# A change to a kernel

A Trainium2 kernel in raw Bass. Each change is traced through the code before it is run; then its result is given, and at the end why.

## The inputs

From the reference program:

~~~python
D_MODEL = 1024
BATCH = 1
SEQ = 1024
DEPTH = 1
CHUNK = 64
Q_BLOCK = 128
MEM_LEN = 256
EPS = 1e-6
MLA_HEADS = 4
MLA_Q_RANK = 256
MLA_KV_RANK = 128
MLA_NOPE = 64
MLA_ROPE = 32
MLA_V = 128
ROPE_THETA = 10000.0
FOX_HEADS = 4
FOX_DIM = 64
CHK_HEADS = 4
CHK_DIM = 64
CHK_LEFT = 8
BAND = (CHK_LEFT + 1) * CHUNK
REL_MAX = 128
REL_SIZE = (CHUNK - 1) + REL_MAX + 1
A_WIDTH = MLA_HEADS * MLA_V
B_WIDTH = FOX_HEADS * FOX_DIM
C_WIDTH = CHK_HEADS * CHK_DIM
MIX_WIDTH = A_WIDTH + B_WIDTH + C_WIDTH
IN_SIZES = (MLA_Q_RANK, MLA_KV_RANK, MLA_ROPE,
            B_WIDTH, B_WIDTH, B_WIDTH, FOX_HEADS,
            C_WIDTH, C_WIDTH, C_WIDTH)
IN_WIDTH = sum(IN_SIZES)
IN_SPLIT_POINTS = tuple(int(v) for v in np.cumsum(IN_SIZES)[:-1])
CROSS_HEADS = 4
CROSS_DIM = 128
CROSS_WIDTH = CROSS_HEADS * CROSS_DIM
FFN_HIDDEN = ((-(-(8 * D_MODEL) // 3) + 255) // 256) * 256
DEPTH_2 = 2
N_A = DEPTH_2 // 2
N_B = DEPTH_2 - N_A
EXPAND = 2
A_WIDTH_2 = EXPAND * D_MODEL
def setup_inputs(seed=0):
    out = dict(first_inputs(seed))
    for name, value in second_inputs(seed + 1).items():
        if name != "x":
            out[name + "_2"] = value
    return out
def setup_inputs(seed=0):
    import zlib
    import numpy as np
    out = dict(_drawn_inputs(seed))
    spreads = {}
    factors = {'norm_cross': 8.0,
     'norm_mem': 8.0,
     'norm_g_2': 4.283,
     'ada_b_2': 3.867,
     'a_scale_2': 3.146,
     'kv_norm_g_2': 8.0,
     'kv_ada_b_2': 8.0,
     'b_sinks_2': 50.548,
     'rel_bias_2': 3.385}
    for name, (base, spread) in spreads.items():
        noise = np.random.default_rng([zlib.crc32(name.encode()), seed]).standard_normal(out[name].shape)
        drawn = base * np.exp(spread * noise) if base else spread * noise
        out[name] = jnp.asarray(drawn.astype(out[name].dtype))
    for name, factor in factors.items():
        out[name] = (out[name] * factor).astype(out[name].dtype)
    return out
~~~

## The kernel

This version passes the check below. Parts that the changes do not touch are left out, as marked.

~~~python
from contextlib import ExitStack
import numpy as np
import concourse.bass as bass
from concourse import mybir
F32 = mybir.dt.float32
F32R = mybir.dt.float32r
BF16 = mybir.dt.bfloat16
ALU = mybir.AluOpType
ACT = mybir.ActivationFunctionType
AX = mybir.AxisListType
P = 128
D = 1024
T = 1024
NK = D // P
HALF = 512
QT = T // P
# ... lines 17 to 21 left out
HD = 64
# ... lines 23 to 29 left out
SWA_HEADS = 16
# ... lines 31 to 59 left out
C_ID, C_ONE, C_CNT, C_EPS = 0, P, 2 * P, 2 * P + 64
# ... lines 61 to 63 left out
def build(nc, dram, out):
    ctx = ExitStack()
    with ctx:
# ... lines 67 to 77 left out
        sink_row = sb("sink_row", [P, SWA_HEADS])
# ... lines 79 to 81 left out
        cact = sb("cact", [P, 8])
# ... lines 83 to 87 left out
        ident, ones = cf[:, C_ID:C_ID + P], cf[:, C_ONE:C_ONE + P]
# ... lines 89 to 98 left out
        h_hi, h_lo = sb("h_hi", [P, NK, T], F32R), sb("h_lo", [P, NK, T], F32R)
        mraw, kv_hi, kv_lo = shared([("mraw", [P, 6, T], F32), ("kv_hi", [P, T], F32R), ("kv_lo", [P, T], F32R)])
        swa_bias, p3, pt3 = shared([("swa_bias", [P, SWA_HEADS, 2 * P], F32), ("p3", [P, 4, 2 * P], F32),
# ... lines 102 to 129 left out
        (swa_q, swa_z, swa_k, swa_v, osb3, gtmp) = shared([
            ("swa_q", [P, NK, T], F32), ("swa_z", [P, NK, T], F32), ("swa_k", [P, 2, T], F32),
# ... lines 132 to 135 left out
        ps = ctx.enter_context(nc.psum_tensor("ps", [P, 8 * HALF], F32))
        def bank(b, n=HALF, at=0):
            return ps[:, b * HALF + at:b * HALF + at + n]
        def pair(p):
            return ps[:, 2 * p * HALF:2 * (p + 1) * HALF]
        chk_vec_d = nc.dram_tensor("chk_vec_d", [HEADS, P, CHK_VEC], F32, kind="Internal").ap()
        swa_vec_d = nc.dram_tensor("swa_vec_d", [SWA_HEADS, P, SWA_VEC], F32, kind="Internal").ap()
# ... lines 143 to 146 left out
        strip_done = [sem(f"strip_done{q}") for q in range(2)]
# ... lines 148 to 174 left out
        kv_k, kv_vt, kv_turned, kv_v, bin_q, bin_z = (sem(n) for n in (
            "kv_k", "kv_vt", "kv_turned", "kv_v", "bin_q", "bin_z"))
# ... lines 177 to 180 left out
        def need(eng, semaphore, value):
            if not isinstance(value, int) or value > 0:
                eng.wait_ge(semaphore, value)
        def strip_split(eng, s, i=0, per=0):
            eng.wait_ge(split_ready[s % 2], s // 2 + 1 + (per // 2) * i)
        def strip_through(eng, s, i=0, per=0):
            eng.wait_ge(strip_done[s % 2], s // 2 + 1 + (per // 2) * i)
# ... lines 188 to 228 left out
        def norm_rstd_ready(eng, n):
            eng.wait_ge(n["sem"]["rstd"], n["done"] + 1)
        def split_plan(order, src, hi, lo, gain, shift=None, norm=None, tmp=None):
            p = dict(order=order, at={k: i for i, k in enumerate(order)}, src=src, hi=hi, lo=lo, gain=gain, shift=shift, norm=norm,
# ... lines 233 to 236 left out
        def split_high(act, p, k):
            i = p["at"][k]
            if p["norm"]:
                act.wait_ge(norm_scaled, p["scaled"] + i + 1)
                src = p["tmp"][:, i % 2, :]
                if p["shift"] is None:
                    ins = act.copy(p["hi"](k), src)
                else:
                    ins = act.activation(p["hi"](k), src, ACT.Identity, bias=p["shift"](k))
            else:
                ins = act.activation(p["hi"](k), p["src"](k), ACT.Copy, scale=p["gain"](k))
# ... lines 248 to 253 left out
        def split_low(dve, p, k):
            i = p["at"][k]
            dve.wait_ge(norm_hi, p["split"] + i + 1)
            hi = rows(p["hi"](k))
            if p["norm"]:
                dve.scalar_tensor_tensor(out=p["lo"](k), in0=p["tmp"][:, i % 2, :], scalar=p["shift"](k), in1=hi,
                                         op0=ALU.add, op1=ALU.subtract).then_inc(norm_lo, 1)
            else:
                dve.scalar_tensor_tensor(out=p["lo"](k), in0=p["src"](k), scalar=p["gain"](k), in1=hi,
# ... lines 263 to 269 left out
        def split_there(eng, p, k=None):
            eng.wait_ge(norm_lo, p["split"] + (len(p["order"]) if k is None else p["at"][k] + 1))
        x_tile = lambda k: xT[:, k, :]
        h_hi_tile, h_lo_tile = (lambda k: h_hi[:, k, :]), (lambda k: h_lo[:, k, :])
        in_order = list(range(NK))
# ... lines 275 to 297 left out
        sp_q = split_plan(in_order, x_tile, h_hi_tile, h_lo_tile, lambda k: gmod[:, 1, k:k + 1],
                          lambda k: adav[:, 24 + k:25 + k], n_kv, tmp5)
        def product(pe, acc, slot, pieces, width=T, before=None, free=None, start=True, stop=True):
            spans = [(a, min(a + HALF, width)) for a in range(0, width, HALF)]
            for j, (w, hi, lo) in enumerate(pieces):
                if before:
                    before(j)
                first, last = start and j == 0, stop and j == len(pieces) - 1
                w_hi, w_lo = split_hi[:, slot, w, :], split_lo[:, slot, w, :]
                for a, b in spans:
                    pe.matmul(acc[:, a:b], w_hi, hi[:, a:b], start=first, stop=False)
                    pe.matmul(acc[:, a:b], w_hi, lo[:, a:b], start=False, stop=False)
                for a, b in spans:
                    mm = pe.matmul(acc[:, a:b], w_lo, hi[:, a:b], start=False, stop=last)
                if free and j < len(pieces) - 1:
                    mm.then_inc(free, 1)
            return mm
        def product_values(pe, accs, slot, kk, hi, lo, first, last):
            w_hi = split_hi[:, slot, 4 * kk:4 * kk + 4, :].rearrange("p a n -> p (a n)")
            w_lo = split_lo[:, slot, 4 * kk:4 * kk + 4, :].rearrange("p a n -> p (a n)")
            for t, acc in enumerate(accs):
                tok = slice(t * P, (t + 1) * P)
                pe.matmul(acc, hi[:, tok], w_hi, start=first, stop=False)
                pe.matmul(acc, hi[:, tok], w_lo, start=False, stop=False)
                mm = pe.matmul(acc, lo[:, tok], w_hi, start=False, stop=last)
            return mm
        def h_pieces(order=range(NK)):
            return [(k, h_hi[:, k, :], h_lo[:, k, :]) for k in order]
        all_h = h_pieces()
        def as_split(pe, p):
            return lambda j: split_there(pe, p, p["order"][j])
        def attention_plan(name, units, per_group, ahead, probs, pt, finish):
# ... lines 330 to 339 left out
            a["slot"], a["before"], ends, at = {}, {}, [], 0
            for u, unit in enumerate(units):
# ... lines 342 to 345 left out
                a["before"][u] = gone[-1] if gone else None
# ... lines 347 to 367 left out
        def batch_copied(eng, a, b):
            kind, n, _ = a["batches"][b]
            if kind == "group":
                eng.wait_ge(a["o_mid"], n)
            else:
                eng.wait_ge(a["copied_" + kind], n)
        def unit_scores(a, u):
            return bank(a["slot"][u], a["units"][u]["n"])
# ... lines 376 to 378 left out
        def attention_pe(pe, a, ready=None):
            units, per = a["units"], a["per"]
            def scores(u):
                unit, old = units[u], a["before"][u]
# ... lines 383 to 386 left out
                elif old is not None:
                    pe.wait_ge(a["max_ready"], old + 1)
                at = unit_scores(a, u)
                for group in unit["scores"]:
                    for j, (q, k, lo, hi) in enumerate(group):
                        mm = pe.matmul(at[:, lo:hi], q, k, start=j == 0, stop=j == len(group) - 1)
                mm.then_inc(a["scored"], 1)
            def turn(u):
                pe.wait_ge(a["exp_done"], u + 1)
                probs = unit_probs(a, u)
                for b, w, b0, nb in a["of_unit"][u]:
                    if b >= 2:
                        batch_copied(pe, a, b - 2)
                    for j in range(nb):
                        mm = pe.transpose(bank(4 + b % 2, P, j * P), probs[:, (b0 + j) * P:(b0 + j + 1) * P], ident)
                    mm.then_inc(a["turned"], 1)
            def weigh(u):
                unit, g = units[u], u // per
                o = bank(6 + g % 2, unit["dv"], (u % per) * unit["dv"])
# ... lines 406 to 414 left out
            def turn_group(g):
# ... lines 416 to 419 left out
                for j in range(4):
                    mm = pe.transpose(bank(4 + b % 2, P, j * P), src[:, j * P:(j + 1) * P], ident)
# ... lines 422 to 431 left out
        def attention_dve(dve, a, link):
            units, per = a["units"], a["per"]
            def maximum(u):
                unit, old = units[u], a["before"][u]
# ... lines 436 to 451 left out
            def copy(u):
                for b, w, b0, nb in a["of_unit"][u]:
                    if a["batches"][b][0] == "dve":
                        dve.wait_ge(a["turned"], w + 1)
                        need(dve, a["weighted"], w - 3)
                        dve.tensor_copy(a["pt"][:, w % 4, 0:nb * P], bank(4 + b % 2, nb * P)).then_inc(a["copied_dve"], 1)
# ... lines 458 to 470 left out
            def normalise(g):
# ... lines 472 to 475 left out
                o = bank(6 + g % 2, per * dv).rearrange("p (h d) -> p h d", d=dv)
# ... lines 477 to 481 left out
            def finish_group(g):
                f = a["finish"]
                src = bank(4 + a["of_group"][g] % 2)
                dve.wait_ge(a["o_turned"], g + 1)
                turned = src.rearrange("p (f q) -> p f q", q=P)
                if f["gate"] is None:
                    dve.wait_ge(a["o_hi"], g + 1)
                    dve.tensor_tensor(f["lo"](g), turned, rows(f["hi"](g)), ALU.subtract).then_inc(a["o_mid"], 1)
                else:
                    need(dve, a["o_lo"], g)
                    dve.tensor_tensor(gtmp[:, :].rearrange("p (f q) -> p f q", q=P), turned, f["gate"](g), ALU.mult)\
                       .then_inc(a["o_mid"], 1)
            def split_gated(g):
                f = a["finish"]
                dve.wait_ge(a["o_hi"], g + 1)
                dve.tensor_tensor(f["lo"](g), gtmp[:, :].rearrange("p (f q) -> p f q", q=P), rows(f["hi"](g)),
                                  ALU.subtract).then_inc(a["o_lo"], 1)
            gated_outputs = a["finish"] and a["finish"]["gate"] is not None
            lag = a["lag"]
            for u in a["steps"]:
# ... lines 502 to 510 left out
                elif 0 <= u < len(units):
# ... lines 512 to 522 left out
        def attention_act(act, a):
            units, per = a["units"], a["per"]
            def exponential(u):
                unit, old = units[u], a["before"][u]
# ... lines 527 to 530 left out
                act.activation(p, unit_scores(a, u) if unit["bias"] is None else p, ACT.Exp,
                               bias=negmax[:, u:u + 1], accum_out=rowsum[:, u:u + 1]).then_inc(a["exp_done"], 1)
            def copy(u):
                for b, w, b0, nb in a["of_unit"][u]:
                    if a["batches"][b][0] == "act":
                        act.wait_ge(a["turned"], w + 1)
                        need(act, a["weighted"], w - 3)
                        act.copy(a["pt"][:, w % 4, 0:nb * P], bank(4 + b % 2, nb * P)).then_inc(a["copied_act"], 1)
            def sink(g):
                u0, u1 = g * per, (g + 1) * per
                act.wait_ge(a["sink_arg"], g + 1)
                act.activation(rowmax[:, u0:u1], rinv[:, u0:u1], ACT.Exp).then_inc(a["sink_exp"], 1)
            def finish_group(g):
                f = a["finish"]
                if f["gate"] is None:
                    act.wait_ge(a["o_turned"], g + 1)
                    src = bank(4 + a["of_group"][g] % 2).rearrange("p (f q) -> p f q", q=P)
# ... lines 548 to 550 left out
                act.copy(f["hi"](g), src).then_inc(a["o_hi"], 1)
# ... lines 552 to 562 left out
        def key_banks(n):
            return [(lo, min(lo + HALF, n)) for lo in range(0, n, HALF)]
# ... lines 565 to 567 left out
        for t in range(QT):
            q_tok = slice(t * P, (t + 1) * P)
            for h in range(HEADS):
                n = (t + 1) * P
                sc = [[(mla_q[0:96, h, q_tok], mla_k[0:96, h, lo:hi], lo, hi)] for lo, hi in key_banks(n)]
                sc[-1].append((ident_bf, chunk_mask, t * P, n))
                mix_units.append(unit(sc, n, [mla_v[:, kb, h * P:(h + 1) * P] for kb in range(t + 1)]))
        for t in range(QT):
            q_tok = slice(t * P, (t + 1) * P)
            for h in range(HEADS):
                n = (t + 1) * P
                r = slice(HD * (h % 2), HD * (h % 2) + HD)
                f = slice(32 * h, 32 * h + 32)
                sc = [[(fox_q[r, h // 2, q_tok], fox_k[r, h // 2, lo:hi], lo, hi),
                       (aug_q[f, q_tok], aug_k[f, lo:hi], lo, hi)] for lo, hi in key_banks(n)]
                sc[-1].append((ident_bf, causal_mask, t * P, n))
                mix_units.append(unit(sc, n, [vbc[:, kb, h * HD:(h + 1) * HD] for kb in range(t + 1)]))
        for t in range(QT):
            q_tok = slice(t * P, (t + 1) * P)
            first = max(0, t - 4)
            for h in range(HEADS):
                r = slice(HD * (h % 2), HD * (h % 2) + HD)
                n = (t + 1 - first) * P
                sc = [[(chk_q[r, h // 2, q_tok], chk_k[r, h // 2, first * P + lo:first * P + hi], lo, hi)]
                      for lo, hi in key_banks(n)]
                mix_units.append(unit(sc, n, [vbc[:, kb, 256 + h * HD:256 + (h + 1) * HD] for kb in range(first, t + 1)],
                                      bias=chk_bias[:, h, CHK_SPAN - n:CHK_SPAN]))
        cross_units = []
        for t in range(QT):
# ... lines 597 to 604 stand in the diff
                r = slice(HD * (h % 2), HD * (h % 2) + HD)
                kv = h // 8
                swa_units.append(unit(
                    [[(swa_q[r, h // 2, t * P:(t + 1) * P], swa_k[r, kv, first * P:(t + 1) * P], 0, n)]], n,
                    [swa_v[:, kb, kv * HD:(kv + 1) * HD] for kb in range(first, t + 1)],
                    bias=swa_bias[:, h, 2 * P - n:2 * P], sink=sinks[:, h:h + 1], sink_index=h // 8 * 8))
        mix_columns = ((0, 512), (512, 768), (768, 1024))
        att_mix = attention_plan("mix", mix_units, HEADS, 2, p1, pt1, None)
        att_mix["dst"] = lambda g: ytok[:, g % QT, mix_columns[g // QT][0]:mix_columns[g // QT][1]]
        def mixed_square(act, g):
            a, b = mix_columns[g // QT]
            act.wait_ge(att_mix["normed"], g + 1)
            need(act, y_sq, g - 1)
            act.activation(sq[:, (g % 2) * HALF:(g % 2) * HALF + b - a], ytok[:, g % QT, a:b], ACT.Square,
                           accum_out=ystat[:, 0, g:g + 1]).then_inc(y_sq, 1)
        def mixed_root(act, p0, p1):
            a, b = mix_columns[p0]
            act.wait_ge(y_sq, QT * p1)
            act.activation(ystat[:, 1, QT * p0:QT * p1], ystat[:, 0, QT * p0:QT * p1], ACT.Sqrt, bias=eps,
                           scale=1.0 / (b - a)).then_inc(y_rms, 1)
        def mixed_inverse(dve, p0, p1):
            dve.wait_ge(y_rms, 2 if p0 else 1)
            dve.reciprocal(ystat[:, 2, QT * p0:QT * p1], ystat[:, 1, QT * p0:QT * p1]).then_inc(y_inv, 1)
            dve.wait_ge(y_inv, 2 if p0 else 1)
        def mixed_scale(dve, part, t):
            a, b = mix_columns[part]
            g = QT * part + t
            dve.tensor_scalar(ytok[:, t, a:b], ytok[:, t, a:b], ystat[:, 2, g:g + 1], None, ALU.mult).then_inc(y_scaled, 1)
        def mixed_act(act, g):
            mixed_square(act, g)
            if g == 2 * QT - 3:
                mixed_root(act, 0, 1)
        def mixed_dve(dve, g):
            if g == 2 * QT - 1:
                mixed_inverse(dve, 0, 1)
            if g >= 2 * QT:
                mixed_scale(dve, 0, g - 2 * QT)
        att_mix["after_act"], att_mix["after_dve"] = mixed_act, mixed_dve
# ... lines 643 to 653 stand in the diff
        swa_one = vflat[0:33, 2 * CHK_VEC:2 * CHK_VEC + SWA_VEC]
        at = 2 * CHK_VEC + SWA_VEC
        chk_vec = vflat[0:HEADS, at:at + CHK_VEC]
        swa_vec = vflat[0:SWA_HEADS, at + CHK_VEC:at + CHK_VEC + SWA_VEC]
        at += CHK_VEC + SWA_VEC
        chk_tab = [vflat[:, at:at + HEADS], vflat[0:REL_SIZE - P, at + HEADS:at + 2 * HEADS]]
        swa_tab = vflat[0:33, at + 2 * HEADS:at + 2 * HEADS + SWA_HEADS]
        assert at + 2 * HEADS + SWA_HEADS <= QT * HALF
        block = ctx.enter_context(nc.Block())
        @block.sync
        def _(sp):
            def load_strip(s, i=0, per=0):
                if not (isinstance(i, int) and s + per * i < 2):
                    strip_split(sp, s - 2, i, per)
                src = dram["strips"][s + per * i] if isinstance(i, int) else \
                    dram["strips"][bass.ds(i * per + s, 1)].rearrange("a p n -> p (a n)")
                sp.dma_start(raw[:, s % 2, :], src).then_inc(raw_loaded[s % 2], 16)
            def load_ada(i, k):
                need(sp, ada_summed, 8 * i + (k - 2 if k >= 3 else (-1, 0, -2)[k]))
                src = dram["ada"][i * 8 + k] if isinstance(i, int) else \
                    dram["ada"][bass.ds(i * 8 + k, 1)].rearrange("a p n -> p (a n)")
                sp.dma_start(ada_raw[:, k % 3, :], src).then_inc(ada_loaded[k % 3], 16)
            sp.dma_start(cols[:, :], dram["cols"]).then_inc(consts_in, 16)
            sp.dma_start(cf[:, :], dram["cf"]).then_inc(consts_in, 16)
            sp.dma_start(mem_raw[:, :, :], dram["memT"]).then_inc(mem_in, 16)
# ... lines 679 to 683 left out
            sp.dma_start(sinks, dram["sinks"].to_broadcast([P, SWA_HEADS])).then_inc(late_in, 16)
# ... lines 685 to 711 left out
        def _(pool):
            def split(r, i=0):
                pool.wait_ge(raw_loaded[r], 16 * i + 16)
                need(pool, strip_done[r], i)
                hi = split_hi[:, r, :, :].rearrange("p a n -> p (a n)")
                lo = split_lo[:, r, :, :].rearrange("p a n -> p (a n)")
                pool.tensor_tensor(hi, raw[:, r, :], ones[:, 0:1].to_broadcast([P, D]), ALU.mult).then_inc(hi_split, 1)
                pool.wait_ge(hi_split, 2 * i + r + 1)
                pool.tensor_tensor(lo, raw[:, r, :], rows(hi), ALU.subtract).then_inc(split_ready[r], 1)
# ... lines 721 to 731 left out
        def _(pe):
            for j in range(4):
                s = S_MEMK + j
                strip_split(pe, s)
                product(pe, bank(j // 2, MEM, (j % 2) * MEM), s % 2,
                        [(k, mem_hi[:, k, :], mem_lo[:, k, :]) for k in range(NK)], MEM,
                        before=as_split(pe, sp_mem) if j == 0 else None).then_inc(strip_done[s % 2], 1)
                if j == 0:
                    pe.wait_ge(consts_in, 16 * 2)
                    pe.wait_ge(mem_sq, 3)
                    for k in range(4):
                        mm = pe.matmul(bank(6, MEM), ones, sq[:, k * MEM:(k + 1) * MEM], start=k == 0, stop=k == 3)
                    mm.then_inc(mem_summed, 1)
            pe.wait_ge(mem_rstd, 2)
            for t in range(2):
                mm = pe.transpose(bank(4, P, t * P), mem_raw[:, 0, t * P:(t + 1) * P], ident)
            mm.then_inc(rstd_turned, 1)
            for j in range(4):
                s = S_MEMV + j
                strip_split(pe, s)
                for kk in range(2):
                    k = 2 * j + kk
                    mm = product_values(pe, [bank(2), bank(3)], s % 2, kk, mem_hi[:, k, :], mem_lo[:, k, :], k == 0, k == NK - 1)
                mm.then_inc(strip_done[s % 2], 1)
# ... lines 756 to 760 left out
            for b, (lo, hi) in ((4, (0, HALF)), (5, (HALF, CHK_VEC))):
                for j in range(2):
                    pe.matmul(bank(b, hi - lo)[0:HEADS, :], chk_tab[j], chk_one[j][:, lo:hi], start=j == 0, stop=j == 1)
            pe.matmul(bank(0, SWA_VEC)[0:SWA_HEADS, :], swa_tab, swa_one, start=True, stop=True).then_inc(vec_summed, 1)
            norm_rstd_ready(pe, n_mix)
            for t in range(QT):
                mm = pe.transpose(bank(6 + t // 4, P, (t % 4) * P), rms[:, t * P:(t + 1) * P], ident)
# ... lines 768 to 771 left out
            for j in range(4):
                s = S_V + j
                strip_split(pe, s)
                for kk in range(2):
                    k = 2 * j + kk
                    mm = product_values(pe, [bank(t) for t in range(QT)], s % 2, kk, h_hi[:, k, :], h_lo[:, k, :],
                                        k == 0, k == NK - 1)
                mm.then_inc(strip_done[s % 2], 1)
            for j in range(12):
# ... lines 781 to 787 left out
                product(pe, pair(j % 2), s % 2, all_h).then_inc(strip_done[s % 2], 1)
# ... lines 789 to 794 left out
            for e in range(2):
                pe.wait_ge(feat_evac, 11 + e)
                product(pe, pair(e), S_UKV % 2, [(e, kv_hi[:, :], kv_lo[:, :])]).then_inc(ukv_k, 1)
            v_hi = split_hi[:, S_UKV % 2, 2:6, :].rearrange("p a n -> p (a n)")
            v_lo = split_lo[:, S_UKV % 2, 2:6, :].rearrange("p a n -> p (a n)")
            for t in range(QT):
                if t >= 4:
                    pe.wait_ge((ukv_act, ukv_dve)[t % 2], (t - 4) // 2 + 2)
                acc, tok = bank(4 + t % 4), slice(t * P, (t + 1) * P)
# ... lines 804 to 806 left out
                mm.then_inc(ukv_tile if t < QT - 1 else strip_done[S_UKV % 2], 1)
            strip_split(pe, S_UQ)
            split_there(pe, sp_cq)
            for h in range(HEADS):
# ... lines 811 to 815 left out
                mm = product(pe, pair(h % 2), S_UQ % 2, [(2 * h + k, q_hi[:, k, :], q_lo[:, k, :]) for k in range(2)])
                mm.then_inc(uq_tile if h < 3 else strip_done[S_UQ % 2], 1)
            def mix_ready(eng, u):
                if u == 0:
                    eng.wait_ge(ukv_act, 5)
                    eng.wait_ge(ukv_dve, 5)
                    eng.wait_ge(kr_copied, 4)
                    eng.wait_ge(uq_act, 4)
                    eng.wait_ge(uq_dve, 4)
                if u == QT * HEADS:
                    eng.wait_ge(aug_done, 16 * 6)
                if u == 2 * QT * HEADS:
                    eng.wait_ge(chk_ready, 2)
            attention_pe(pe, att_mix, mix_ready)
            def turn_mixed(f):
                pe.wait_ge(y_scaled, QT if f < 4 else 2 * QT if f < 6 else 3 * QT)
                for c in range(2):
                    j = 2 * f + c
                    need(pe, y_lo_done, j - 3)
                    for t in range(4):
                        mm = pe.transpose(bank(2 + j % 4, P, t * P), ytok[:, 4 * c + t, f * P:(f + 1) * P], ident)
# ... lines 837 to 842 left out
            for j in range(8):
# ... lines 844 to 846 left out
                product(pe, pair(j % 2), s % 2, all_h, before=mixed_tile if j == 0 else None,
                        free=h_free if j == 7 else None).then_inc(strip_done[s % 2], 1)
            for j in range(4):
# ... lines 850 to 855 left out
                product(pe, pair(j % 2), s % 2, all_h, before=as_split(pe, sp_cross) if j == 0 else None)\
                    .then_inc(strip_done[s % 2], 1)
                if j == 0:
                    norm_sum(pe, n_cross)
            def cross_ready(eng, u):
                if u == 0:
                    eng.wait_ge(cq_evac, 4)
            attention_pe(pe, att_cross, cross_ready)
            pe.wait_ge(att_cross["o_mid"], QT)
            for j in range(4):
                s = S_CO + j
                strip_split(pe, s)
                for e in range(2):
                    need(pe, co_res, 2 * j + e - 1)
                    mm = product(pe, pair(e), s % 2, [(4 * e + k, h_hi[:, k, :], h_lo[:, k, :]) for k in range(4)],
                                 free=h_free if j == 3 and e == 1 else None)
                    mm.then_inc(strip_done[s % 2] if e else co_tile, 1)
            def ffn_group(i, hid, first, ada):
                s0, per = (S_FFN, 0) if first else (S_FFN_FULL, FFN_STRIPS)
                g0, o0 = (0, 0) if first else (FFN_REST + HID * i, 8 + 8 * i)
                for j in range(hid):
# ... lines 877 to 881 left out
                    product(pe, pair(0), 0, h_pieces(cross_order) if first and j == 0 else all_h,
                            before=as_split(pe, sp_ffn) if first and j == 0 else None).then_inc(strip_done[0], 1)
# ... lines 884 to 890 left out
                    product(pe, pair(1), 1, all_h).then_inc(strip_done[1], 1)
                tiles = 8 // hid
                def down(o, ks):
                    if first and o < 2:
                        pe.wait_ge(n_ffn["sem"]["root"], n_ffn["done"] + 1)
                    elif 0 in ks:
                        pe.wait_ge(ffn_res, o0 + o - 1)
                    return product(pe, pair(2 + o % 2), (2 * hid + o // tiles) % 2,
                                   [(hid * (o % tiles) + k, act_hi[:, k, :], act_lo[:, k, :]) for k in ks],
                                   before=(lambda j: pe.wait_ge(ffn_lo, g0 + ks[j] + 1)) if o == 0 else None,
                                   start=ks[0] == 0, stop=ks[-1] == hid - 1)
                every = list(range(hid))
                for o in range(8):
# ... lines 904 to 910 left out
                    elif o == 1:
# ... lines 912 to 914 left out
                    mm.then_inc(strip_done[st % 2] if o % tiles == tiles - 1 else ffn_tile, 1)
                    if ada and o == 6:
                        pe.wait_ge(ada_summed, 8 * i + 8)
                        pe.wait_ge(ffn_gate, g0 + hid)
                        for t in range(16):
                            ins = pe.matmul(bank(0, 1, t), ada_acc[:, t * P:(t + 1) * P], ones[:, 0:1], start=True, stop=True)
# ... lines 921 to 930 left out
            def pool_group(i):
                s0, per = S_POOL, POOL_STRIPS
                for j in range(4):
# ... lines 934 to 938 left out
                    elif j < 2:
# ... lines 940 to 942 left out
                    product(pe, pair(j % 2), j % 2, all_h, before=as_split(pe, sp_pool) if begin else None)\
                        .then_inc(strip_done[j % 2], 1)
                for half in range(2):
                    for e in range(2):
# ... lines 947 to 952 left out
                        product(pe, pair(e), st % 2, all_h).then_inc(strip_done[st % 2], 1)
                    st = 6 + 3 * half
                    strip_split(pe, s0 + st, i, per)
                    for e in range(2):
                        pe.wait_ge(pool_sz, 4 * i + 2 * half + e + 1)
                        if half == 0 and e == 0:
                            pe.wait_ge(pool_plo, 4 * i + 4)
                        mm = product(pe, pair(e), st % 2, [(4 * e + k, p_hi[:, k, :], p_lo[:, k, :]) for k in range(4)])
                        mm.then_inc(strip_done[st % 2] if e else pool_tile, 1)
                for o in range(8):
                    st = 10 + o // 2
                    if o % 2 == 0:
                        strip_split(pe, s0 + st, i, per)
                    if o < 2:
                        pe.wait_ge(pool_g, 4 * i + 3 + o)
                    else:
                        pe.wait_ge(pool_res, 8 * i + o - 1)
                    mm = product(pe, pair(o % 2), st % 2,
                                 [(4 * (o % 2) + k, y_hi[:, k, :], y_lo[:, k, :]) for k in range(4)],
                                 before=(lambda k: pe.wait_ge(pool_ylo, 4 * i + k + 1)) if o == 0 else None)
                    mm.then_inc(strip_done[st % 2] if o % 2 else pool_tile, 1)
            pool_group(0)
            with pe.Fori(1, POOL_GROUPS) as i:
                pool_group(i)
            norm_sum(pe, n_kv)
            pe.wait_ge(pool_res, 8 * POOL_GROUPS)
            for e in range(2):
                strip_split(pe, S_KV + e)
                product(pe, pair(2 + e), (S_KV + e) % 2, all_h, before=None if e else as_split(pe, sp_kv),
                        free=h_free if e else None).then_inc(strip_done[(S_KV + e) % 2], 1)
# ... lines 983 to 1003 stand in the diff
            for j in range(8):
                s = S_BOUT + j
                strip_split(pe, s)
                need(pe, bout_res, j - 1)
                product(pe, pair(j % 2), s % 2, all_h).then_inc(strip_done[s % 2], 1)
            norm_sum(pe, n_fin)
        @block.scalar
        def _(act):
            chain = [0]
            def link(ins):
                chain[0] += 1
                ins.then_inc(act_chain, 1)
                act.wait_ge(act_chain, chain[0])
            act.wait_ge(consts_in, 16 * 2)
            act.wait_ge(mem_in, 16)
            for k in range(NK):
                split_high(act, sp_mem, k)
            for c in range(2):
                act.activation((sq, sq_sum)[c][:, :], mem_raw[:, 4 * c:4 * c + 4, :].rearrange("p k m -> p (k m)"), ACT.Square)\
                   .then_inc(mem_sq, 1)
            act.wait_ge(mem_summed, 1)
            split_there(act, sp_mem)
            act.activation(mem_raw[:, 0, :], bank(6, MEM), ACT.Sqrt, bias=eps, scale=1.0 / D).then_inc(mem_rstd, 1)
            for k in range(NK):
# ... lines 1028 to 1031 left out
            act.copy(tok_rstd[:, 0:2], bank(4, 2 * P).rearrange("p (t c) -> p t c", c=P)[:, :, 0]).then_inc(rstd_cols, 1)
# ... lines 1033 to 1035 left out
            for m in range(2):
                act.activation(mem_v[:, m, :], bank(2 + m), ACT.Copy, scale=tok_rstd[:, m:m + 1]).then_inc(memv_evac, 1)
            act.wait_ge(vec_summed, 1)
            act.copy(chk_vec[:, 0:HALF], bank(4)[0:HEADS, :]).then_inc(vec_copied, 1)
            act.copy(chk_vec[:, HALF:CHK_VEC], bank(5, CHK_VEC - HALF)[0:HEADS, :]).then_inc(vec_copied, 1)
            act.copy(swa_vec, bank(0, SWA_VEC)[0:SWA_HEADS, :]).then_inc(vec_copied, 1)
# ... lines 1042 to 1045 left out
            act.dma_start(swa_vec_d, swa_vec.unsqueeze(1).to_broadcast([SWA_HEADS, P, SWA_VEC])).then_inc(vec_out, 16)
# ... lines 1047 to 1054 left out
            for t in range(0, QT, 2):
                act.activation(vbc[:, t, :], bank(t), ACT.Copy, scale=tok_rstd[:, 2 + t:3 + t]).then_inc(v_evac[0], 1)
# ... lines 1057 to 1065 left out
            link(act.activation(mraw[0:HEADS, 5, :], mraw[0:HEADS, 4, :], ACT.Exp))
# ... lines 1067 to 1086 left out
            for t in range(0, QT, 2):
                act.wait_ge(ukv_tile, t + 1)
                act.copy(mla_v[:, t, :], bank(4 + t % 4)).then_inc(ukv_act, 1)
            for h in range(HEADS):
# ... lines 1091 to 1094 left out
                act.mul(mla_q[0:NOPE, h, :], pair(h % 2)[0:NOPE, :], (NOPE + ROPE) ** -0.5).then_inc(uq_act, 1)
            attention_act(act, att_mix)
            for f in range(NK):
                if f == 2:
                    mixed_root(act, 1, 3)
                for c in range(2):
                    j = 2 * f + c
                    act.wait_ge(y_turned, j + 1)
                    act.activation(h_hi[:, f, c * HALF:(c + 1) * HALF], bank(2 + j % 4), ACT.Copy, scale=col("outn", f)).then_inc(y_hi_done, 1)
# ... lines 1104 to 1119 left out
            act.activation(cact[:, :], col("c", 0, 8), ACT.Silu).then_inc(cact_ready, 1)
# ... lines 1121 to 1135 left out
            def ffn_group(i, hid, first):
                g0 = 0 if first else FFN_REST + HID * i
                for j in range(hid):
                    act.wait_ge(ffn_gate, g0 + j + 1)
                    act.activation(gated[:, j % 2, :], gated[:, j % 2, :], ACT.Silu).then_inc(ffn_silu, 1)
# ... lines 1141 to 1159 left out
            for g in range(POOL_GROUPS):
# ... lines 1161 to 1166 left out
                for half in range(2):
                    for e in range(2):
# ... lines 1169 to 1171 left out
                        act.activation(sz[:, e, :], pair(e), ACT.Silu).then_inc(pool_sz, 1)
                    for e in range(2):
                        t = 2 * half + e
                        act.wait_ge(pool_g, 4 * g + t + 1)
                        act.copy(y_hi[:, t, :], (pool_a, pool_b)[e][:, 16:]).then_inc(pool_yhi, 1)
            for k in range(NK):
                act.wait_ge(pool_res, 8 * (POOL_GROUPS - 1) + k + 1)
                norm_square(act, n_kv, k)
            norm_root(act, n_kv)
            for k in range(NK):
                split_high(act, sp_kv, k)
            for k in range(NK):
                if k < NK - 1:
                    act.wait_ge(h_free, NK - 1 + 3 + k + 1)
                else:
                    strip_through(act, S_KV + 1)
                split_high(act, sp_q, k)
            split_there(act, sp_q)
            act.dma_start(x_spill_d, xT[:, :, :].rearrange("p k t -> p (k t)")).then_inc(x_spilled, 16)
            strip_through(act, S_KV)
            for kv in range(2):
                for e in range(2):
                    act.copy(swa_k[HD * e:HD * e + HD, kv, :], pair(2)[HD * kv:HD * kv + HD, :]).then_inc(kv_k, 1)
            act.wait_ge(x_spilled, 16)
            act.dma_start(swa_bias[:, :, :], bass.AP(swa_vec_d.tensor, P - 1, [[SWA_VEC - 1, P], [P * SWA_VEC, SWA_HEADS], [1, 2 * P]]))\
# ... lines 1197 to 1206 stand in the diff
            for k in range(NK):
                act.wait_ge(bout_res, k + 1)
                norm_square(act, n_fin, k)
                act.activation(out_sb[:, k, :], xT[:, k, :], ACT.Copy, scale=col("final2", k)).then_inc(out_scaled, 1)
            norm_root(act, n_fin)
            for i in range(NK - len(POOL_OUT)):
                act.wait_ge(out_dve, i + 1)
                act.dma_start(out[:, i, :], out_sb[:, i, :]).then_inc(out_done, 16)
            for i, k in enumerate(POOL_OUT):
                act.wait_ge(out_pool, i + 1)
                act.dma_start(out[:, k, :], out_sb[:, k, :]).then_inc(out_done, 16)
            act.wait_ge(out_done, 16 * NK)
        @block.vector
        def _(dve):
            chain = [0]
            def link(ins):
                chain[0] += 1
                ins.then_inc(dve_chain, 1)
                dve.wait_ge(dve_chain, chain[0])
            dve.wait_ge(consts_in, 16 * 2)
            dve.wait_ge(mem_in, 16)
            for k in range(NK):
                split_low(dve, sp_mem, k)
            dve.wait_ge(mem_sq, 2)
            dve.tensor_tensor(sq[:, :], sq[:, :], sq_sum[:, :], ALU.add).then_inc(mem_sq, 1)
# ... lines 1232 to 1238 left out
            for j in range(2):
                strip_through(dve, S_MEMK + 2 * j + 1)
                dve.tensor_tensor(mem_k[:, 2 * j:2 * j + 2, :], bank(j).rearrange("p (h m) -> p h m", m=MEM),
# ... lines 1242 to 1246 left out
            for t in range(1, QT, 2):
                dve.tensor_scalar(vbc[:, t, :], bank(t), tok_rstd[:, 2 + t:3 + t], None, ALU.mult).then_inc(v_evac[1], 1)
# ... lines 1249 to 1282 left out
            for j in range(8):
                dstf, factor = ((fox_q, HD ** -0.5), (fox_k, 1.0), (chk_q, HD ** -0.5), (chk_k, 1.0))[j // 2]
# ... lines 1285 to 1300 left out
            for t in range(1, QT, 2):
# ... lines 1302 to 1305 left out
                dve.tensor_copy(mla_v[:, t, :], bank(4 + t % 4)).then_inc(ukv_dve, 1)
# ... lines 1307 to 1318 left out
            for f in range(NK):
# ... lines 1320 to 1324 left out
                for c in range(2):
                    j = 2 * f + c
                    dve.wait_ge(y_hi_done, j + 1)
                    dve.scalar_tensor_tensor(out=h_lo[:, f, c * HALF:(c + 1) * HALF], in0=bank(2 + j % 4), scalar=col("outn", f),
                                             in1=rows(h_hi[:, f, c * HALF:(c + 1) * HALF]), op0=ALU.mult, op1=ALU.subtract)\
# ... lines 1330 to 1368 left out
            def ada_add(i, k):
                r = k % 3
                dve.wait_ge(ada_loaded[r], 16 * ((3, 3, 2)[r] * i + k // 3 + 1))
                if k == 0:
                    dve.tensor_scalar(ada_acc[:, :], ada_raw[:, r, :], cact[:, 0:1], None, ALU.mult).then_inc(ada_summed, 1)
                else:
                    dve.wait_ge(ada_summed, 8 * i + k)
                    dve.scalar_tensor_tensor(out=ada_acc[:, :], in0=ada_raw[:, r, :], scalar=cact[:, k:k + 1],
                                             in1=ada_acc[:, :], op0=ALU.mult, op1=ALU.add).then_inc(ada_summed, 1)
            def ffn_group(i, hid, first, ada, end=False):
# ... lines 1379 to 1395 left out
                for o in range(8):
# ... lines 1397 to 1405 left out
                    if ada and o == 6:
                        dve.wait_ge(ada_cols, i + 1)
                        dve.tensor_tensor(adav[:, bass.ds(i * 16, 16)], bank(0, 16), cols[:, bass.ds(i * 16 + COLS["adab"], 16)], ALU.add)\
# ... lines 1409 to 1457 left out
                        else:
                            strip_through(dve, s0 + 6 + 3 * half)
                        dve.wait_ge(pool_sz, 4 * g + t + 1)
                        if e == 0:
                            dve.wait_ge(pool_ylo if half else pool_plo, 4 * g + (2 if half else 4))
                        dve.scalar_tensor_tensor(out=(pool_a, pool_b)[e][:, 16:], in0=pair(e), scalar=col("ascale", 4 * g + t),
                                                 in1=sz[:, e, :], op0=ALU.mult, op1=ALU.mult).then_inc(pool_g, 1)
                    for e in range(2):
                        t = 2 * half + e
                        dve.wait_ge(pool_yhi, 4 * g + t + 1)
                        dve.tensor_tensor(y_lo[:, t, :], (pool_a, pool_b)[e][:, 16:], rows(y_hi[:, t, :]), ALU.subtract)\
                           .then_inc(pool_ylo, 1)
                for o in range(8):
                    if o % 2 == 0:
                        dve.wait_ge(pool_tile, 6 * g + 2 + o // 2 + 1)
                    else:
                        strip_through(dve, s0 + 10 + o // 2)
                    need(dve, pool_res, 8 * g + o - 7)
                    dve.scalar_tensor_tensor(out=xT[:, o, :], in0=pair(o % 2), scalar=adav[:, 16 + o:17 + o],
                                             in1=xT[:, o, :], op0=ALU.mult, op1=ALU.add).then_inc(pool_res, 1)
                    for k in late_tiles(o) if g == POOL_GROUPS - 1 else ():
                        norm_add(dve, n_kv, k)
            norm_add(dve, n_kv, NK - 1)
            norm_inverse(dve, n_kv)
            norm_rstd_ready(dve, n_kv)
# ... lines 1483 to 1489 stand in the diff
            dve.wait_ge(late_in, 16 * 2)
            attention_dve(dve, att_swa, link)
            for j in range(8):
                strip_through(dve, S_BOUT + j)
                if j == 0:
                    dve.wait_ge(x_again, 16)
                dve.scalar_tensor_tensor(out=xT[:, j, :], in0=pair(j % 2), scalar=adav[:, 40 + j:41 + j],
                                         in1=xT[:, j, :], op0=ALU.mult, op1=ALU.add).then_inc(bout_res, 1)
                for k in late_tiles(j):
                    norm_add(dve, n_fin, k)
            norm_add(dve, n_fin, NK - 1)
            norm_inverse(dve, n_fin)
            norm_rstd_ready(dve, n_fin)
            dve.wait_ge(out_scaled, NK)
            for k in range(NK - len(POOL_OUT)):
                dve.tensor_tensor(out_sb[:, k, :], out_sb[:, k, :], rms5[:, :], ALU.mult).then_inc(out_dve, 1)
def _strip_tiles(w, tiles, k0, nk):
    parts = [w[(k0 + k) * P:(k0 + k + 1) * P, t * P:(t + 1) * P] for t in tiles for k in range(nk)]
    parts += [np.zeros((P, P), w.dtype)] * (8 - len(parts))
    return np.stack(parts, 1).reshape(P, 8 * P)
def _strip_rows(w, k0):
    return np.concatenate([w[k0 * P:(k0 + 1) * P], w[(k0 + 1) * P:(k0 + 2) * P]], 1)
def _strips(v):
    out = []
    w_ckv = v["w_ckv"][0]
    out += [_strip_tiles(w_ckv, [t], 0, 8) for t in range(4)]
# ... lines 1516 to 1522 left out
    out += [_strip_rows(np.concatenate([fv, cv], 1), 2 * j) for j in range(4)]
    feats = np.concatenate([c_q, c_kv, misc, fq, fk, cq, ck], 1)
    out += [_strip_tiles(feats, [t], 0, 8) for t in range(12)]
    uq = v["w_uq"][0].reshape(256, HEADS, 96)
    uq = np.concatenate([uq, uq[:, :, 80:96], uq[:, :, 64:80]], 2).reshape(256, HEADS * P)
    ukv = v["w_ukv"][0].reshape(P, HEADS, NOPE + MLA_DV)
    ukv = np.concatenate([ukv[:, :, :NOPE].reshape(P, 256), ukv[:, :, NOPE:].reshape(P, 512)], 1)
    out += [_strip_tiles(ukv, range(6), 0, 1)]
    out += [_strip_tiles(uq, range(4), 0, 2)]
    out += [_strip_tiles(v["w_o"][0], [t], 0, 8) for t in range(8)]
    out += [_strip_tiles(v["w_cq"][0], [t], 0, 8) for t in range(4)]
    out += [_strip_tiles(v["w_co"][0], [2 * t, 2 * t + 1], 0, 4) for t in range(4)]
    gu, down = v["w_gu"][0], v["w_down"][0]
    for k0 in [0] + list(range(FFN_REST, FFN_TILES, HID)):
        hid = HID if k0 else FFN_REST
        for t in range(k0, k0 + hid):
            out += [_strip_tiles(gu, [t], 0, 8), _strip_tiles(gu, [FFN_TILES + t], 0, 8)]
        n = 8 // hid
        out += [_strip_tiles(down, range(n * o, n * o + n), k0, hid) for o in range(hid)]
    a_in, a_out = v["a_w_in_2"][0], v["a_w_out_2"][0]
    for g in range(POOL_GROUPS):
        wg = v["a_w_group_2"][0, g]
        u = [_strip_tiles(a_in, [4 * g + j], 0, 8) for j in range(4)]
        z = [_strip_tiles(a_in, [16 + 4 * g + j], 0, 8) for j in range(4)]
        gg = [_strip_tiles(wg, [2 * j, 2 * j + 1], 0, 4) for j in range(2)]
# ... lines 1548 to 1554 stand in the diff
def _columns(a):
    return np.asarray(a).reshape(-1, P).T
def _constants():
    cf = np.zeros((P, N_CF), np.float32)
    cf[:, C_ID:C_ID + P] = np.eye(P)
    cf[:, C_ONE:C_ONE + P] = 1.0
    t = np.arange(16)
    for g, w in enumerate(POOL_WINDOWS):
        cf[:, C_CNT + 16 * g:C_CNT + 16 * g + 16] = w / np.minimum(t + 1, w)
    cf[:, C_EPS] = EPS
    cf[:, C_EPS + 1] = EPS * EPS
    q, k = np.arange(P)[:, None], np.arange(P)[None, :]
    masks = [np.eye(P), np.where(k // CHUNK <= q // CHUNK, 0.0, NEG), np.where(k <= q, 0.0, NEG)]
    cb = np.concatenate(masks, 1).astype(mybir.dt.np(BF16))
    pos = np.arange(T, dtype=np.float32)
    inv = np.float32(10000.0) ** (-np.arange(0, ROPE, 2, dtype=np.float32) / np.float32(ROPE))
    ang = pos[None, :] * inv[:, None]
    cos, sin = np.cos(ang), np.sin(ang)
    table = np.concatenate([cos, cos, -sin, sin], 0).astype(np.float32)
    rope = np.stack([table * np.float32((NOPE + ROPE) ** -0.5), table], 1)
    t = np.arange(CHK_VEC)
    rel = np.clip(CHK_SPAN - 1 - t, -(CHUNK - 1), P) + CHUNK - 1
    chk_one = (np.arange(REL_SIZE)[:, None] == rel[None, :]).astype(np.float32)
    dist = 2 * P - 1 - np.arange(SWA_VEC)
    n = np.maximum(dist, 0)
# ... lines 1580 to 1590 left out
def kernel(**inputs):
# ... lines 1592 to 1607 left out
    arrays["swa_tab"] = np.concatenate([v["rel_bias_2"], np.ones((1, SWA_HEADS), np.float32)], 0)
# ... lines 1609 to 1618 left out
~~~

## The check

Each version is built for the chip and then run in the instruction-level simulator with its race detector on. The run must end, and the outputs must be finite and agree with the reference within bounds. A version can fail by a data race, a semaphore race, a deadlock, NaN or inf, wrong values, a read of memory that it has not written, or a refusal by the build. The simulator fills memory that was never written with NaN and refuses most reads of bytes that still belong to an earlier tile.

## Change 1, to the kernel above

~~~diff
--- before.py
+++ after.py
@@ -597,8 +597,8 @@
             for h in range(HEADS):
                 cross_units.append(unit([[(cross_q[:, h, t * P:(t + 1) * P], mem_k[:, h, :], 0, MEM)]], MEM,
                                         [mem_v[:, kb, h * P:(h + 1) * P] for kb in range(2)]))
-        swa_units = []
-        for t in range(QT):
+        swa_units, swa_order = [], list(range(1, QT)) + [0]
+        for t in swa_order:
             first = max(0, t - 1)
             n = (t + 1 - first) * P
             for h in range(SWA_HEADS):
@@ -643,11 +643,12 @@
         att_cross = attention_plan("cross", cross_units, HEADS, 3, p2, pt2, dict(
             osb=lambda g: osb2[:, g % 2, :], depth=2, gate=None,
             hi=lambda g: h_hi[:, 0:4, g * P:(g + 1) * P], lo=lambda g: h_lo[:, 0:4, g * P:(g + 1) * P]))
+        def swa_place(tensor, g):
+            t = swa_order[g // 2]
+            return tensor[:, 4 * (g % 2):4 * (g % 2) + 4, t * P:(t + 1) * P]
         att_swa = attention_plan("swa", swa_units, 8, 3, p3, pt3, dict(
             osb=lambda g: osb3[:, :], depth=1,
-            gate=lambda g: swa_z[:, 4 * (g % 2):4 * (g % 2) + 4, (g // 2) * P:(g // 2 + 1) * P],
-            hi=lambda g: h_hi[:, 4 * (g % 2):4 * (g % 2) + 4, (g // 2) * P:(g // 2 + 1) * P],
-            lo=lambda g: h_lo[:, 4 * (g % 2):4 * (g % 2) + 4, (g // 2) * P:(g // 2 + 1) * P]))
+            gate=lambda g: swa_place(swa_z, g), hi=lambda g: swa_place(h_hi, g), lo=lambda g: swa_place(h_lo, g)))
         att_swa["sink_arg"], att_swa["sink_exp"] = sem("swa_sink_arg"), sem("swa_sink_exp")
         vflat = vbc[:, :, :].rearrange("p t n -> p (t n)")
         chk_one = [vflat[:, 0:CHK_VEC], vflat[0:REL_SIZE - P, CHK_VEC:2 * CHK_VEC]]
@@ -983,21 +984,26 @@
             for j in range(16):
                 s = S_BIN + j
                 strip_split(pe, s)
-                if 2 <= j < 10:
-                    pe.wait_ge(bin_q, j - 1)
-                elif j >= 10:
-                    pe.wait_ge(bin_z, j - 9)
-                product(pe, pair(j % 2), s % 2, all_h, before=None if j else as_split(pe, sp_q)).then_inc(strip_done[s % 2], 1)
+                if j == 2:
+                    pe.wait_ge(kv_k, 4)
+                elif j == 3:
+                    pe.wait_ge(kv_v, 1)
+                elif 4 <= j < 12:
+                    pe.wait_ge(bin_z, j - 3)
+                elif j >= 12:
+                    pe.wait_ge(bin_q, j - 11)
+                product(pe, pair(j % 4), s % 2, all_h, before=None if j else as_split(pe, sp_q)).then_inc(strip_done[s % 2], 1)
                 if j == 0:
                     pe.wait_ge(kv_vt, 1)
                     for t in range(QT):
-                        mm = pe.transpose(bank(6 + t // 4, P, (t % 4) * P), swa_z[:, 0, t * P:(t + 1) * P], ident)
+                        mm = pe.transpose(bank(6 + t // 4, P, (t % 4) * P), swa_q[:, NK - 1, t * P:(t + 1) * P], ident)
                     mm.then_inc(kv_turned, 1)
             def swa_ready(eng, u):
+                if u == 2:
+                    eng.wait_ge(bin_q, 8)
                 if u == 0:
-                    eng.wait_ge(bin_q, 8)
+                    eng.wait_ge(bin_q, 6)
                     eng.wait_ge(kv_k, 4)
-                    eng.wait_ge(bin_z, 8)
                     eng.wait_ge(kv_v, 1)
             attention_pe(pe, att_swa, swa_ready)
             pe.wait_ge(att_swa["o_lo"], 2 * QT)
@@ -1197,10 +1203,12 @@
                .then_inc(swa_in, 16)
             for j in range(8):
                 strip_through(act, S_BIN + j)
-                act.mul(swa_q[:, j, :], pair(j % 2), HD ** -0.5).then_inc(bin_q, 1)
+                act.activation(swa_z[:, j, :], pair(j % 4), ACT.Silu).then_inc(bin_z, 1)
             for j in range(8):
                 strip_through(act, S_BIN + 8 + j)
-                act.activation(swa_z[:, j, :], pair(j % 2), ACT.Silu).then_inc(bin_z, 1)
+                act.mul(swa_q[:, j, :], pair(j % 4), HD ** -0.5).then_inc(bin_q, 1)
+                if j == 0:
+                    act.activation(cact[:, :], cact[:, :], ACT.Exp)
             attention_act(act, att_swa)
             act.wait_ge(att_swa["o_lo"], 2 * QT)
             act.dma_start(xT[:, :, :].rearrange("p k t -> p (k t)"), x_spill_d).then_inc(x_again, 16)
@@ -1483,7 +1491,7 @@
             split_scaled(dve, sp_kv)
             split_scaled(dve, sp_q)
             strip_through(dve, S_KV + 1)
-            dve.tensor_copy(swa_z[:, 0, :], pair(3)).then_inc(kv_vt, 1)
+            dve.tensor_copy(swa_q[:, NK - 1, :], pair(3)).then_inc(kv_vt, 1)
             dve.wait_ge(kv_turned, 1)
             dve.tensor_copy(swa_v[:, :, :].rearrange("p t n -> p (t n)"), pair(3)).then_inc(kv_v, 1)
             dve.wait_ge(swa_in, 16)
@@ -1548,7 +1556,7 @@
         out += u + z[0:2] + gg[0:1] + z[2:4] + gg[1:2]
         out += [_strip_tiles(a_out, [2 * o, 2 * o + 1], 4 * g, 4) for o in range(4)]
     out += [_strip_tiles(v["w_kv_2"], [t], 0, 8) for t in range(2)]
-    out += [_strip_tiles(v["b_w_in_2"][0], [t], 0, 8) for t in range(16)]
+    out += [_strip_tiles(v["b_w_in_2"][0], [t], 0, 8) for t in list(range(8, 16)) + list(range(8))]
     out += [_strip_tiles(v["b_w_out_2"][0], [t], 0, 8) for t in range(8)]
     assert len(out) == N_STRIPS
     return np.stack(out)
~~~

### Trace

1. Hunks, in the diff's order.
 - `swa_units`: the query tiles run 1..7 then 0, through `swa_order`.
 - `att_swa`: `gate`, `hi` and `lo` map group g to token tile `swa_order[g // 2]` of `swa_z`, `h_hi`, `h_lo`.
 - PE: the 16 BIN products use `pair(j % 4)`, all eight banks, with new waits on `kv_k`, `kv_v`, `bin_z`, `bin_q`. The V transposes read `swa_q[:, NK - 1]`. `swa_ready` splits its `bin_q` wait over u=0 and u=2 and drops the `bin_z` wait.
 - Scalar: the silu into `swa_z` comes first, the scaled copy into `swa_q` second, with an in-place Exp on `cact` after the first q tile.
 - Vector: the V scratch moves from `swa_z[:, 0]` to `swa_q[:, 7]`.
 - Host: strips of `b_w_in_2` are emitted 8..15 then 0..7.

2. Weight order. Formerly strips 0..7 fed `swa_q` and 8..15 fed `swa_z`. Now strip j (j<8) holds tile 8+j, and the scalar engine writes `swa_z[:, j, :]`. Strip 8+j holds tile j and fills `swa_q[:, j, :]`. The count stays 16, so `assert len(out) == N_STRIPS` is unaffected. Values agree.

3. PSUM pairs, reader against writer. Product j writes `pair(j % 4)`. The z readers use `pair(j % 4)` after `strip_through(act, S_BIN + j)`. The q readers use `pair(j % 4)` after `S_BIN + 8 + j`, and (8+j)%4 = j%4. They match.

4. Reuse of the pairs. Is every earlier reader finished?
 - j=0,1 (banks 0-3): the last pool readers are covered by `pe.wait_ge(pool_res, 8 * POOL_GROUPS)` before the KV products.
 - j=2 (banks 4,5): these hold K from `pair(2 + e)` at e=0. The scalar engine reads it in four copies, each incrementing `kv_k`, and the wait is for 4.
 - j=3 (banks 6,7): these hold V, then the transposes. The first vector copy raises `kv_vt`, which precedes the transposes. The second raises `kv_v`, and j=3 waits for 1.
 - j=4 waits `bin_z` 1, which is product 0's reader. j=7 waits 4, product 3's reader. j=11 waits 8, product 7's reader.
 - j=12 waits `bin_q` 1, product 8's reader. j=15 waits 4, product 11's reader.
 Each wait names exactly the former tenant, so no bank is overwritten or shared while it is read.

5. Could the new waits close a cycle? At j=2 PE needs `kv_k` 4. The scalar engine first passes `split_there(act, sp_q)`, `strip_through(act, S_KV)` and the issue of the spill DMA, none of which needs product 2. At j=3 PE needs `kv_v`. The vector engine needs `kv_turned`, incremented right after product 0. The vector engine's `swa_in` wait comes after `kv_v`. The scalar engine waits for `x_spilled`, a DMA it has already issued, and then for product 0. The last z and q evacuations wait only for products PE has reached. No cycle.

6. V scratch in `swa_q[:, 7]`. The vector engine writes it, increments `kv_vt`, PE waits for 1, and the eight transposes read that same tile; dtype F32 as before. The scalar engine overwrites it at j=7 of the q loop after `strip_through(act, S_BIN + 15)`. Product 15 follows the transposes on PE, and the Trainium skill's TensorE page states that matmuls start and complete in program order. The final q tile therefore lands after the reads.

7. Shared storage. `swa_q` and `swa_z` come from `shared([...])`, whose other tenants are partly left out. Could an old tenant still be alive under `swa_q[:, 7]` when the vector engine writes it, or under `swa_z[:, 1..7]` when the scalar engine now writes them early? The vector write follows `split_scaled(dve, sp_q)` and `strip_through(dve, S_KV + 1)`; PE is then past all pool-group products, and the vector engine's own pool work is finished. In the former code `swa_z[:, 0]` was written at that very point. The scalar engine writes `swa_z` after `split_there(act, sp_q)`, so the normalisation scratch `tmp5` has been read, and after product 0. Pool buffers such as `y_hi` and `sz` have had their last printed uses by then. No printed line gives a live tenant; the exact offsets are not visible.

8. `swa_ready` at u=0 waits for `bin_q` 6: q tiles 0..5 are evacuated, from products 8..13. Products 12 and 13 used pairs 0 and 1, so banks 0-3 are free. Products 14 and 15 may still be read in banks 4-7. Units 0 and 1 are heads 0 and 1, both in q tile `h // 2` = 0, already written. Score banks come from `a["slot"]`, whose assignment is left out; `turn` takes banks 4,5 and `weigh` takes 6,7, which leaves 0..3 for scores.

9. Can `turn(0)` write bank 4 while q tile 6 is still read from it? `turn` waits for `exp_done` ≥ 1. That exponential stands in `attention_act`, after all eight q copies on the scalar queue, which the skill's PSUM page calls strict FIFO. In addition u=2 waits for `bin_q` 8, and the plan runs 3 units ahead. `weigh(0)` comes after its turn. Closed both ways.

10. Dropped `bin_z` 8 wait. `finish_group` reads `swa_z` through `gate(g)` after `o_turned`. PE has already waited for `bin_z` 8 at j=11, and `o_turned` comes from PE later. The gate data is ordered. Units from u=2 on need q tile 1 and up; all are written at `bin_q` 8.

11. Is `ready` called at u=2? The calling line is left out. `mix_ready` already depends on calls at u = 32 and u = 64, so the callback is not confined to unit 0.

12. Tile order. Units 0..15 have t=1, n=256, keys 0..1. Units 96..111 have t=7 and keys 6..7; units 112..127 have t=0, n=128. Group 0 is heads 0..7 of t=1 and writes `h_hi[:, 0:4, P:2P]`. Group 1 writes tiles 4..7 of the same tokens, group 14 writes t=0 with heads 0..7, and group 15 the rest. All 16 rectangles are distinct and cover `h_hi` and `h_lo`. Bias slice `2 * P - n:2 * P` and `sink_index` travel with the unit. The final `o_lo` wait of `2 * QT` = 16 is still the group count.

13. Plan with n falling from 256 to 128. The slot lines are left out, but the mix list drops from n=1024 to n=128 at u=32, so the builder of the plan meets shrinking widths already. `p3` and `pt3` need no more room than before.

14. `h_hi` overwritten by attention while products read it? The scalar copy into `h_hi` follows `o_mid` and PE's own transposes, which come after product 15 in PE order. Closed.

15. The Exp on `cact`. It is [P, 8], written by Silu long before and read by the vector engine only in `ada_add`, during the FFN. The scalar engine has since waited on later vector increments (`norm_lo` through `split_there(act, sp_q)`), so those reads precede the write. The write of `cact` precedes them as well, since `ada_add` consumes it. No printed later reader exists. exp(silu(c)) is finite for ordinary c. In place, same shape, SBUF: legal. It apparently brings the exp table in early; the following copies and multiplications do not need another set.

16. Weighing. The riskiest new access is the early score write at u=0 with `bin_q` only at 6. It is closed by products 12 and 13 being the last users of banks 0-3, and by `exp_done` for banks 4-7. The scratch in `swa_q[:, 7]` is second, closed by `strip_through` of strip 15. What remains open is only the hidden layout and plan lines. The forecast is a pass.

Verdict before the run: it passes the check (chance of passing: 88 in 100).

### Result

The version passed the check.

## Why change 1 passed

A near version failed with a data race:

~~~text
PsumBankConflict: PSUM bank conflict (core 0): PE WRITE(ps) and the earlier Activation READ(ps) both use PSUM bank 0, partitions 0-31, and nothing orders them: the earlier instruction is Activation instruction #560 and engine PE is only synchronized with Activation instructions through #559.
Prior Instruction I-11268 : ACT Activation wait:S[strip_done0]>=91 out=[dt.float32@swa_q_set+6144:[[8192, 128], [1, 1024]]] in=[dt.float32@ps_set:[[4096, 128], [1, 1024]], 0, 0.125, 0] func=ActivationFunctionType.Identity  update:S[bin_q]++1
[cut]
~~~

From that version to this one:

~~~diff
--- before.py
+++ after.py
@@ -985,9 +985,13 @@
                 s = S_BIN + j
                 strip_split(pe, s)
-                if 2 <= j < 10:
-                    pe.wait_ge(bin_z, j - 1)
-                elif j >= 10:
-                    pe.wait_ge(bin_q, j - 9)
-                product(pe, pair(j % 2), s % 2, all_h, before=None if j else as_split(pe, sp_q)).then_inc(strip_done[s % 2], 1)
+                if j == 2:
+                    pe.wait_ge(kv_k, 4)
+                elif j == 3:
+                    pe.wait_ge(kv_v, 1)
+                elif 4 <= j < 12:
+                    pe.wait_ge(bin_z, j - 3)
+                elif j >= 12:
+                    pe.wait_ge(bin_q, j - 11)
+                product(pe, pair(j % 4), s % 2, all_h, before=None if j else as_split(pe, sp_q)).then_inc(strip_done[s % 2], 1)
                 if j == 0:
                     pe.wait_ge(kv_vt, 1)
@@ -996,7 +1000,8 @@
                     mm.then_inc(kv_turned, 1)
             def swa_ready(eng, u):
-                if u < SWA_HEADS and u % 2 == 0:
-                    eng.wait_ge(bin_q, u // 2 + 1)
+                if u == 2:
+                    eng.wait_ge(bin_q, 8)
                 if u == 0:
+                    eng.wait_ge(bin_q, 6)
                     eng.wait_ge(kv_k, 4)
                     eng.wait_ge(kv_v, 1)
@@ -1199,8 +1204,8 @@
             for j in range(8):
                 strip_through(act, S_BIN + j)
-                act.activation(swa_z[:, j, :], pair(j % 2), ACT.Silu).then_inc(bin_z, 1)
+                act.activation(swa_z[:, j, :], pair(j % 4), ACT.Silu).then_inc(bin_z, 1)
             for j in range(8):
                 strip_through(act, S_BIN + 8 + j)
-                act.mul(swa_q[:, j, :], pair(j % 2), HD ** -0.5).then_inc(bin_q, 1)
+                act.mul(swa_q[:, j, :], pair(j % 4), HD ** -0.5).then_inc(bin_q, 1)
                 if j == 0:
                     act.activation(cact[:, :], cact[:, :], ACT.Exp)
~~~

The weak place is the first score write of `attention_pe`. At u=0 the scalar engine may still be reading q tiles out of PSUM. The rule, from the message and from the PSUM page: two engines on one bank and the same partitions must be ordered, whatever addresses they use.

In the near version `pair(j % 2)` put q tile 6 in `pair(0)`, bank 0. The message agrees: `swa_q_set+6144` is 6 × 1024 elements, read from `ps_set` offset 0, scale 0.125. PE's last wait before attention was `bin_q` 6 at j=15 (`j - 9`), which covers q tiles 0 to 5. `swa_ready` at u=0 asked only for `bin_q` 1. So PE knew Activation through #559, while tile 6's read was #560. The PE write is likely the first score matmul, since the message does not name its instruction.

Here `pair(j % 4)` sends tiles 6 and 7 to `pair(2)` and `pair(3)`, banks 4 to 7. The last readers of banks 0 to 3 are q tiles 4 and 5, and `eng.wait_ge(bin_q, 6)` at u=0 covers exactly these. `eng.wait_ge(bin_q, 8)` at u=2, and `exp_done` before `turn(0)`, cover the rest. Before the change, `bin_q` 8 and `bin_z` 8 at u=0 had ordered everything.

The trace in hindsight. The forecast was right. Step 8 decided it: "Products 12 and 13 used pairs 0 and 1", here as the last users of these pairs, which with `bin_q` 6 is the condition the near version lacked, and step 9 closed banks 4 to 7. One aside in step 10 is false but harmless: not every unit from u=2 on needs q tile 1 and up, since units 16 and 17 (t=2, heads 0 and 1) read q tile 0 again; `bin_q` 8 at u=2 covers all eight tiles either way. The waits recounted in step 4 (`bin_z` 1 to 8, `bin_q` 1 to 4) each name the former tenant of the pair. Step 8 rested on the left-out slot lines for scores staying in banks 0 to 3, step 7 on hidden storage offsets, step 11 on the unseen call of `ready`, and step 13 on the plan's left-out lines. The pass settles these for the simulator: no conflict, stale read or deadlock was reported. Chip behaviour was not run.

To carry over. When a wait before the first write of a new phase is lowered, list the last reader of every PSUM bank that phase writes and check that the lowered count, or a later wait ahead of that bank's first write, covers it; a count that only covers the operand, as `bin_q` 1 did for q tile 0, does not free the bank.
